# A change to a kernel

A Trainium2 kernel in Tile for eight cores. Each change is traced through the code before it is run; then its result is given, and at the end why.

## The inputs

From the reference program:

~~~python
D_MODEL = 2048
BATCH = 1
SEQ = 256
DEPTH = 1
MLA_HEADS = 16
MLA_QK_DIM = 128
MLA_V_DIM = 128
MLA_Q_RANK = 512
MLA_KV_RANK = 256
IDX_HEADS = 16
IDX_DIM = 64
IDX_TOPK_MAX = 256
Q_BLOCK = 128
GLA_HEADS = 4
GLA_KEY_DIM = D_MODEL // 2
GLA_VAL_DIM = D_MODEL
GLA_GATE_RANK = 16
GLA_GATE_TAU = 16.0
GLA_CHUNK = 64
FFN_HIDDEN = -(-8 * D_MODEL // (3 * 256)) * 256
N_MIXERS = 2
DEEPNORM_ALPHA = (2 * DEPTH) ** 0.25
DEEPNORM_BETA = (8 * DEPTH) ** -0.25
NORM_EPS = 1e-5
kernel_name = "hybrid_dsa_gla_deepnorm"
_drawn_inputs = setup_float32
def setup_float32(seed: int = 0) -> dict:
    key = jax.random.key(0)
    ks = iter(jax.random.split(key, 64))
    def nrm(shape, scale):
        return jax.random.normal(next(ks), shape, jnp.float32) * scale
    def gain(n):
        return 1.0 + nrm((n,), 0.02)
    D, F = D_MODEL, FFN_HIDDEN
    beta = DEEPNORM_BETA
    inp = {"x": nrm((BATCH, SEQ, D), 1.0)}
    inp["l0_w_in"] = nrm((D, MLA_Q_RANK + MLA_KV_RANK + IDX_DIM + IDX_HEADS), D ** -0.5)
    inp["l0_q_norm"] = gain(MLA_Q_RANK)
    inp["l0_kv_norm"] = gain(MLA_KV_RANK)
    inp["l0_w_uq"] = nrm((MLA_Q_RANK, MLA_HEADS * MLA_QK_DIM), MLA_Q_RANK ** -0.5)
    inp["l0_w_qidx"] = nrm((MLA_Q_RANK, IDX_HEADS * IDX_DIM), MLA_Q_RANK ** -0.5)
    inp["l0_w_uk"] = nrm((MLA_HEADS, MLA_QK_DIM, MLA_KV_RANK), MLA_KV_RANK ** -0.5)
    inp["l0_w_uv"] = nrm((MLA_HEADS, MLA_KV_RANK, MLA_V_DIM), MLA_KV_RANK ** -0.5)
    inp["l0_w_out"] = nrm((MLA_HEADS * MLA_V_DIM, D), beta * (MLA_HEADS * MLA_V_DIM) ** -0.5)
    inp["l0_ln1_g"] = gain(D)
    inp["l0_ln1_b"] = nrm((D,), 0.02)
    inp["l0_ffn_gate"] = nrm((D, F), D ** -0.5)
    inp["l0_ffn_up"] = nrm((D, F), D ** -0.5)
    inp["l0_ffn_down"] = nrm((F, D), beta * F ** -0.5)
    inp["l0_ln2_g"] = gain(D)
    inp["l0_ln2_b"] = nrm((D,), 0.02)
    inp["l1_w_in"] = nrm((D, 2 * GLA_KEY_DIM + 2 * GLA_VAL_DIM + GLA_GATE_RANK), D ** -0.5)
    inp["l1_w_gk_up"] = nrm((GLA_GATE_RANK, GLA_KEY_DIM), GLA_GATE_RANK ** -0.5)
    inp["l1_b_gk"] = nrm((GLA_KEY_DIM,), 0.1)
    inp["l1_head_norm"] = gain(GLA_VAL_DIM // GLA_HEADS)
    inp["l1_w_out"] = nrm((GLA_VAL_DIM, D), beta * GLA_VAL_DIM ** -0.5)
    inp["l1_ln1_g"] = gain(D)
    inp["l1_ln1_b"] = nrm((D,), 0.02)
    inp["l1_ffn_gate"] = nrm((D, F), D ** -0.5)
    inp["l1_ffn_up"] = nrm((D, F), D ** -0.5)
    inp["l1_ffn_down"] = nrm((F, D), beta * F ** -0.5)
    inp["l1_ln2_g"] = gain(D)
    inp["l1_ln2_b"] = nrm((D,), 0.02)
    return inp
def setup_float32(seed=0):
    import zlib
    import numpy as np
    out = dict(_drawn_inputs(seed))
    spreads = {}
    factors = {'l0_q_norm': 5.219,
     'l0_kv_norm': 8.0,
     'l0_ln1_g': 2.674,
     'l0_ln1_b': 2.734,
     'l0_ln2_g': 2.791,
     'l0_ln2_b': 2.75}
    for name, (base, spread) in spreads.items():
        noise = np.random.default_rng([zlib.crc32(name.encode()), seed]).standard_normal(out[name].shape)
        drawn = base * np.exp(spread * noise) if base else spread * noise
        out[name] = __import__('jax').numpy.asarray(drawn.astype(out[name].dtype))
    for name, factor in factors.items():
        out[name] = (out[name] * factor).astype(out[name].dtype)
    return out
def setup_inputs():
    return {k: jnp.asarray(v).astype(jnp.bfloat16) for k, v in setup_float32(0).items()}
~~~

## The kernel

This version passes the check below. Parts that the changes do not touch are left out, as marked.

~~~python
from contextlib import ExitStack
import concourse.bass as bass
import concourse.masks as masks
from concourse import mybir
BF = mybir.dt.bfloat16
F32 = mybir.dt.float32
I32 = mybir.dt.int32
ACT = mybir.ActivationFunctionType
ALU = mybir.AluOpType
AX = mybir.AxisListType
ENG = mybir.EngineType
ALL = ("core_a", "core_b", "hbm")
EPS = 1e-5
ALPHA = 2.0 ** 0.25
NEG = -1.0e30
P = 106
def input_shard_spec():
    return {
        "l0_w_in": (None, ALL),
        "l0_w_uq": (None, ALL),
        "l0_w_uk": (ALL, None, None),
        "l0_w_uv": (ALL, None, None),
        "l0_w_out": (None, ALL),
        "l0_ffn_gate": (None, ALL),
        "l0_ffn_up": (None, ALL),
        "l0_ffn_down": (ALL, None),
    }
def kernel(tc, ins, outs):
    nc = tc.nc
    V, S, T, GP = nc.vector, nc.scalar, nc.tensor, nc.gpsimd
# ... lines 31 to 33 left out
    with ExitStack() as es:
# ... lines 35 to 38 left out
        def sb(shape, dt, name):
            return pool.tile(shape, dt, name=name)
        def sa(shape, dt, name):
            return pool_a.tile(shape, dt, name=name)
        def bank(name, dt=F32):
            return pp.tile([128, 512 if dt == F32 else 1024], dt, name=name, tag="bank")
        def hold(name, dt=F32):
            return pp.tile([128, 512 if dt == F32 else 1024], dt, name=name, tag="hold", bufs=4)
        ld = nc.sync.dma_start
        OWN = sb([P, 8, 64], BF, "OWN")
        G = [sb([P, 8, 256], BF, f"G{l}") for l in range(2)]
        GS = sb([128, 8, 4], F32, "GS")
        MK = sb([128, 4, 128], BF, "MK")
        O = {g: sb([128, 8, 2, n], BF, f"O{g}") for g, n in (("A", 64), ("B", 128))}
        RG = {g: sb([128, 8, 2, n], BF, f"RG{g}") for g, n in (("A", 64), ("B", 128))}
        OE = [sb([128, 8, 64], BF, f"OE{i}") for i in range(2)]
        RGE = [sb([128, 8, 66], BF, f"RGE{i}") for i in range(2)]
        SR = [sb([128, 8, 2], F32, f"SR{a}") for a in range(2)]
        RES = {g: sb([128, 8, 16], BF, f"RES{g}") for g in "EACD"}
        Y = {g: sb([128, 8, n], BF, f"Y{g}") for g, n in (("H", 256), ("C", 128), ("D", 128))}
        OU = [sb([128, 16, 128], BF, f"OU{a}") for a in range(2)]
# ... lines 60 to 68 left out
        es.enter_context(tc.manual_schedule(engines={ENG.PE, ENG.Pool, ENG.DVE, ENG.Activation, ENG.SP}))
        def bcast(dst, src, **kw):
            sem = sems.pop(0)
            inc = cc.remote_dma_broadcast_einops(dst, src, remote_sem=sem, **kw)
            cc.wait_inc(sem, inc, acquire=[dst])
# ... lines 74 to 84 left out
        idb = sb([128, 128], BF, "idb")
# ... lines 86 to 101 left out
        lnrow = sa([16, 2, 128], BF, "lnrow")
# ... lines 103 to 124 left out
        def warm(n, w=512):
            wp = bank("warm")
            for _ in range(n):
                T.matmul(wp[:, 0:w], junk[:, 0:128], junk[:, 0:w], start=True, stop=True)
        ones_f = sb([128, 128], F32, "ones_f")
# ... lines 130 to 136 left out
        tm = sa([64, 65], F32, "tm")
# ... lines 138 to 147 left out
        def x_tr(a, h):
            for j0, j1, eng in ((0, 5, V.tensor_copy), (5, 8, S.copy)):
                tp = bank("tp", BF)
                for j in range(j0, j1):
                    T.transpose(tp[:, (j - j0) * 128 : (j - j0) * 128 + 128], xv[:, a, h, j], idb[:])
                eng(
                    xT[:, h, j0:j1, a * 128 : a * 128 + 128],
                    tp[:, 0 : (j1 - j0) * 128].rearrange("p (j t) -> p j t", t=128),
                )
        def x_mm(a, h):
            for j in range(8):
                T.matmul(pj[a][:P, 0:128], wi[:, h, j], xT[:, h, j, a * 128 : a * 128 + 128], start=h == 0 and j == 0, stop=h == 1 and j == 7)
        def pay_own(a):
            pv = pj[a][:P, 0:128].rearrange("p (s t) -> p s t", t=16)
            S.mul(pay_o[:, :, 0, a], pv, gcol[:])
            V.scalar_tensor_tensor(out=pay_o[:, :, 1, a], in0=pv, scalar=gcol[:], in1=pay_o[:, :, 0, a], op0=ALU.mult, op1=ALU.subtract)
        def pay_nat(a):
            for l, eng in ((0, S.copy), (1, V.tensor_copy)):
                eng(pay[:, l, a * 128 : a * 128 + 128].rearrange("p (s t) -> p s t", t=16), pay_o[:, :, l, a])
        swp = sa([64, 64], F32, "swp")
# ... lines 168 to 173 left out
        V.tensor_reduce(out=s0[:], in_=idf[:].rearrange("p (q c) -> p c q", q=4), axis=AX.X, op=ALU.add)
# ... lines 175 to 181 left out
        V.tensor_scalar(out=pi[:, 1:2], in0=pi[:, 0:1], scalar1=15, scalar2=None, op0=ALU.bitwise_and)
        V.tensor_scalar(out=pi[:, 2:3], in0=pi[:, 0:1], scalar1=16, scalar2=None, op0=ALU.bitwise_and)
        V.tensor_scalar(out=pi[:, 3:4], in0=pi[:, 0:1], scalar1=32, scalar2=None, op0=ALU.bitwise_and)
        pf = sa([64, 4], F32, "pf")
        V.tensor_copy(pf[:], pi[:])
        V.tensor_scalar(out=pf[:, 0:1], in0=pf[:, 2:3], scalar1=-8.0, scalar2=None, op0=ALU.mult)
        V.scalar_tensor_tensor(out=pf[:, 0:1], in0=pf[:, 3:4], scalar=4.0, in1=pf[:, 0:1], op0=ALU.mult, op1=ALU.add)
        V.tensor_tensor(out=pf[:, 0:1], in0=pf[:, 0:1], in1=pf[:, 1:2], op=ALU.subtract)
# ... lines 190 to 199 left out
        V.tensor_scalar(out=wdm[:], in0=wdm[:], scalar1=pf[:, 0:1], scalar2=0.0, op0=ALU.add, op1=ALU.is_gt)
        bia = sa([64, 128], F32, "bia")
        V.tensor_scalar(out=bia[:], in0=wdm[:, bass.ds(pid_v * (-16) + 112, 128)], scalar1=NEG, scalar2=None, op0=ALU.mult)
# ... lines 203 to 219 left out
        warm(4, 128)
        stp = bank("stp")
        for a in range(2):
            T.matmul(stp[:, 2 * a : 2 * a + 2], sq[:, a * 128 : a * 128 + 128], flg[:], start=True, stop=True)
        spay = sa([128, 4], F32, "spay")
        V.tensor_copy(spay[:], stp[:, 0:4])
        V.tensor_copy(swp[:, 0:32], idf[:64, 32:64])
        V.tensor_copy(swp[:, 32:64], idf[:64, 0:32])
        c16 = sa([16, 16, 8], BF, "c16")
        V.tensor_copy(c16[:], idf[0:16, 0:16].unsqueeze(2).broadcast_to([16, 16, 8]))
        eq8 = sa([128, 8], F32, "eq8")
        V.tensor_reduce(out=eq8[:], in_=idf[:].rearrange("p (c q) -> p q c", c=16), axis=AX.X, op=ALU.add)
        bones = sb([128, 16, 8], F32, "bones")
        V.tensor_scalar(out=bones[:], in0=eq8[:].unsqueeze(1).broadcast_to([128, 16, 8]), scalar1=1.0 / 2048, scalar2=None, op0=ALU.mult)
        ide = sb([128, 130], BF, "ide")
        V.tensor_copy(ide[:, 0:128], idf[:])
        V.memset(ide[:, 128:129], 1.0)
        V.memset(ide[:, 129:130], -1.0)
        idn = sb([128, 128], BF, "idn")
        V.tensor_scalar(out=idn[:], in0=idf[:], scalar1=-1.0, scalar2=None, op0=ALU.mult)
        bcast(GS[:], spay[:], repeat="R p f -> S p R f")
        xo = sa([128, 2, 256], BF, "xo")
        lnown = sa([2, 2, 128], BF, "lnown")
        wo = sb([128, 16, 256], BF, "wo")
        wor = ins["l0_w_out"].rearrange("(h p) c -> p h c", p=128)
# ... lines 245 to 248 left out
        dr = ins["l0_ffn_down"]
        def ld_g(c0, c1, k0, k1):
            d0 = c0 - 64 if c0 >= 64 else 640 + c0
            ld(out=gu[:, k0:k1, d0 : d0 + c1 - c0], in_=gr[:, k0:k1, c0:c1])
        def ld_u(c0, c1, k0, k1):
            ld(out=gu[:, k0:k1, 704 + c0 : 704 + c1], in_=ur[:, k0:k1, c0:c1])
        def hold_g(c, k):
            GP.memset(gu[0:1, k, c : c + 1], 0.0)
        GP.memset(xo[0:1, 0, 0:1], 0.0)
        ld(out=xo[:], in_=xr[:, :, bass.ds(pid_s * 256, 256)])
        for i, n_ in enumerate(("g", "b")):
            ld(out=lnown[:, i], in_=ins[f"l0_ln1_{n_}"][bass.ds(pid_s * 256, 256)].rearrange("(j p) -> j p", p=128))
        ld(out=wuq[:, 0:4], in_=ins["l0_w_uq"][0:424].rearrange("(r p) c -> p r c", p=P))
        ld(out=wuq[0:88, 4], in_=ins["l0_w_uq"][424:512])
        uv = ins["l0_w_uv"].rearrange("h r v -> r h v")
        ld(out=wo[:, 0:8], in_=wor[:, 0:8])
        ld(out=wuv[88:106, 0], in_=uv[0:18])
        ld(out=wuv[:, 1], in_=uv[18:124])
        ld(out=wuv[:, 2], in_=uv[124:230])
        ld(out=wuv[0:26, 3], in_=uv[230:256])
        ld(out=wo[:, 8:16], in_=wor[:, 8:16])
        for k in range(0, 16, 4):
            ld_g(64, 320, k, k + 4)
            if k < 12:
                ld_u(64, 320, k, k + 4)
        wl = sa([P, 2, 4, 32], BF, "wl")
        for l in range(2):
            GP.tensor_tensor(
                out=wl[:, l],
                in0=OWN[:, 7, l * 32 : l * 32 + 32].unsqueeze(1).broadcast_to([P, 4, 32]),
                in1=hsel[:].unsqueeze(2).broadcast_to([P, 4, 32]),
                op=ALU.mult,
            )
        wuk = sa([P, 4, 2, 128], BF, "wuk")
        for hh in range(2):
            tp = bank("tpk", BF)
            for r in range(4):
                T.transpose(tp[:P, r * 128 : r * 128 + 128], wukn[:, hh, r * P : r * P + P], idb[:])
            S.copy(wuk[:, :, hh], tp[:P, 0:512].rearrange("p (r d) -> p r d", r=4))
        kx = [sa([128, 256], BF, f"kx{l}") for l in range(2)]
        def kx_mm(l):
            kxp = bank(f"kxp{l}")
            T.matmul(kxp[:, 0:256], ksel[:].rearrange("p a d -> p (a d)"), G[l][:, 7], start=True, stop=True)
            S.copy(kx[l][:], kxp[:, 0:256])
        qi = [hold("qi0"), hold("qi1")]
        for b in range(2):
            for mm in range(4):
                m = 4 * b + mm
                for l in range(2):
                    for r in range(5):
                        T.matmul(qi[b][:, mm * 32 : mm * 32 + 32], wq[:, r, m * 128 : m * 128 + 128], OWN[:, r, l * 32 : l * 32 + 32], start=mm == 0 and l == 0 and r == 0, stop=l == 1 and r == 4, skip_group_check=True)
                if m == 5:
                    kx_mm(0)
            if b == 0:
                wcp = hold("wcp")
                for l in range(2):
                    T.matmul(wcp[:, 0:4], wl[:, l].rearrange("p a t -> p (a t)"), gsel[:], start=l == 0, stop=l == 1)
            qv = qi[b][:, 0:128].rearrange("p (m t) -> p m t", m=4)
            ms = slice(4 * b, 4 * b + 4)
            V.tensor_copy(bdh[0:64, ms, 0:32], qv[0:64])
            V.tensor_copy(bdh[64:128, ms, 32:64], qv[64:128])
            for e in range(2):
                ps, cs = slice(64 * e, 64 * e + 64), slice(32 * e, 32 * e + 32)
                V.tensor_tensor(out=bdl[ps, ms, cs], in0=qv[ps], in1=bdh[ps, ms, cs], op=ALU.subtract)
        wsel = sa([128, 4, 32], F32, "wsel")
        V.tensor_tensor(
            out=wsel[:],
            in0=s0[:].unsqueeze(1).broadcast_to([128, 4, 32]),
            in1=wcp[:, 0:4].unsqueeze(2).broadcast_to([128, 4, 32]),
            op=ALU.mult,
        )
        kps, qps = [], []
        def k_mm(hh, n0, n1):
            if n0 == 0:
                kps.append(hold("kp"))
            for n in range(n0, n1):
                T.matmul(kps[hh][:, 0:256], wuk[:, n // 2, hh], G[n % 2][:, 4 + n // 2], start=n == 0, stop=n == 7)
        ss = sa([128, 2, 2], F32, "ss")
        rsd = sa([128, 2, 2], F32, "rsd")
        scq = sa([128, 2], F32, "scq")
        dg = sa([128, 2, 128], F32, "dg")
        rls, lgs = [], {}
        def lg_a(g):
            lg = lgs[g] = (hold if g == 3 else bank)("lg")
            for w_ in (bdh, bdl):
                for mm in range(2):
                    T.matmul(lg[64 * mm : 64 * mm + 64, 0:256], w_[:, 2 * g + mm], kx[0][:], start=w_ is bdh, stop=False, skip_group_check=True)
        def lg_b(g):
            lg = lgs[g]
            for mm in range(2):
                T.matmul(lg[64 * mm : 64 * mm + 64, 0:256], bdh[:, 2 * g + mm], kx[1][:], start=False, stop=True, skip_group_check=True)
            rl = sa([128, 256], F32, f"rl{g}")
            rls.append(rl)
            if g % 2 == 0:
                S.activation(rl[:], lg[:, 0:256], ACT.Relu)
            else:
                V.tensor_scalar(out=rl[:], in0=lg[:, 0:256], scalar1=0.0, scalar2=None, op0=ALU.max)
        sc = hold("sc")
        def sc_mm(g):
            for h in range(2):
                T.matmul(sc[:, h * 32 : h * 32 + 32], rls[g][:, h * 128 : h * 128 + 128], wsel[:, g], start=g == 0 and h == 0, stop=g == 3, skip_group_check=True)
        gb = sb([128, 16, 2], BF, "gb")
        lno = sb([128, 2, 2], F32, "lno")
        lna = sb([128, 2, 2], F32, "lna")
        xg = sb([128, 2, 256], F32, "xg")
        xres = sb([128, 2, 256], F32, "xres")
        nab = sb([128, 2, 6, 2], F32, "nab")
        g2b2 = sb([128, 2, 128], BF, "g2b2")
        def vecs0():
            S.copy(lno[:].rearrange("p i m -> p (i m)"), tpl[:, 32:36])
            S.mul(lna[:].rearrange("p i m -> p (i m)"), tpl[:, 32:36], ALPHA)
            S.copy(gb[:], tpl[:, 0:32].rearrange("p (i k) -> p k i", i=2))
            for m in range(2):
                S.copy(RGE[m][:, :, 64:66], gb[:].rearrange("p (r m) c -> p r m c", m=2)[:, :, m])
        def vecs1():
            for m in range(2):
                S.mul(xg[:, m], tpx[:, m * 256 : m * 256 + 256], lna[:, 0, m : m + 1])
        def vecs2():
            S.mul(xres[:], tpx[:, 0:512].rearrange("p (m t) -> p m t", m=2), ALPHA)
        V.tensor_reduce(out=ss[:].rearrange("p a c -> p (a c)"), in_=GS[:].rearrange("p r c -> p c r"), axis=AX.X, op=ALU.add)
        lg_a(0)
        kx_mm(1)
        lg_a(1)
        lg_a(2)
# ... lines 373 to 376 left out
        lg_a(3)
        lg_b(3)
        sc_mm(0)
        sc_mm(1)
        sc_mm(2)
        for a in range(2):
            S.mul(dg[:, a], idf[:], rsd[:, a, 1:2])
        S.activation(dum[:], rsd[:, 0, 0:1], ACT.Exp)
        nscq = sa([128, 2], F32, "nscq")
        GP.tensor_scalar(out=scq[:], in0=rsd[:, :, 0], scalar1=128.0 ** -0.5, scalar2=None, op0=ALU.mult)
        GP.tensor_scalar(out=nscq[:], in0=rsd[:, :, 0], scalar1=-(128.0 ** -0.5), scalar2=None, op0=ALU.mult)
        sc_mm(3)
        k_mm(0, 0, 3)
        scs = sa([128, 64], F32, "scs")
        V.tensor_copy(scs[:], sc[:, 0:64])
        wt = bank("wt")
        T.transpose(wt[0:64, 0:128], scs[:], idf[:])
        W = sa([64, 128], F32, "W")
        V.tensor_tensor(out=W[:], in0=wt[0:64, 0:128], in1=bia[:], op=ALU.add)
        k_mm(0, 3, 8)
        tpl = bank("tpl", BF)
        for i in range(2):
            T.transpose(tpl[:, i * 16 : i * 16 + 16], lnrow[:, i], idb[0:16, 0:16])
            T.transpose(tpl[:, 32 + i * 2 : 34 + i * 2], lnown[:, i], idb[0:2, 0:2])
        tpx = bank("tpx", BF)
        for m in range(2):
            for a in range(2):
                T.transpose(tpx[:, m * 256 + a * 128 : m * 256 + a * 128 + 128], xo[:, a, m * 128 : m * 128 + 128], idb[:])
        vecs0()
        vecs1()
        kr = sa([128, 2, 256], F32, "kr")
        S.copy(kr[:, 0], kps[0][:, 0:256])
        Wk = sa([64, 128], F32, "Wk")
        mx = sa([64, 64], F32, "mx")
        def tk_max(i):
            V.max(mx[:, 8 * i : 8 * i + 8], (Wk if i else W)[:])
        def tk_rep(i):
            V.match_replace(out=Wk[:], in_to_replace=mx[:, 8 * i : 8 * i + 8], in_values=(Wk if i else W)[:], imm_value=-3.0e30)
        for i in range(8):
            tk_max(i)
            if i < 7:
                tk_rep(i)
        qh = sa([128, 2, 256], BF, "qh")
        ql = sa([128, 2, 256], BF, "ql")
        kh = sa([128, 2, 256], BF, "kh")
        kl = sa([128, 2, 256], BF, "kl")
        vv = sa([128, 2, 2, 128], BF, "vv")
        e_, r_ = slice(0, 64), slice(64, 256)
        GR = {"E": (0, 64, 0, 64), "A": (64, 64, 64, 128), "B": (128, 128, 0, 256)}
        mxa, nb, su, rs, pe, tpp, pT, op = {}, {}, {}, {}, {}, {}, {}, {}
        for g, (t0, nt, pb, n) in GR.items():
            ps = slice(pb, pb + nt)
            mxa[g] = sa([128, 2], F32, f"mxa{g}")[ps]
            nb[g] = sa([128, 2], F32, f"nb{g}")[ps]
            su[g] = sa([128, 2], F32, f"su{g}")[ps]
            rs[g] = sa([128, 2], F32, f"rs{g}")[ps]
            pe[g] = sa([128, 2, n], BF, f"pe{g}")[ps]
            pT[g] = sa([128, 2, max(n // 128, 1), nt], BF, f"pT{g}")
        mone = sa([64, 2], F32, "mone")
        GP.memset(mone[:], -1.0)
        def k_scale(cs):
            n = cs.stop - cs.start
            GP.tensor_tensor(out=kr[:, :, cs], in0=kr[:, :, cs], in1=rk[:, cs].unsqueeze(1).broadcast_to([128, 2, n]), op=ALU.mult)
        def q_mm(qp, cs, hh, o0, n0=0, n1=10):
            w = cs.stop - cs.start
            for n in range(n0, n1):
                r, l = n // 2, n % 2
                T.matmul(
                    qp[:, o0 : o0 + w],
                    wuq[:, r, hh * 128 : hh * 128 + 128],
                    G[l][:, r, cs],
                    start=o0 == 0 and n == 0,
                    stop=n == 9,
                    skip_group_check=True,
                )
        def q_hi(qp, cs, hs):
            w = cs.stop - cs.start
            S.copy(qh[:, hs, cs], qp[:, 0 : (hs.stop - hs.start) * w].rearrange("p (h t) -> p h t", t=w))
        def q_fix(qp, cs, hs):
            w = cs.stop - cs.start
            for hh in range(hs.start, hs.stop):
                o0 = (hh - hs.start) * w
                T.matmul(qp[:, o0 : o0 + w], idn[:], qh[:, hh, cs], start=False, stop=True, skip_group_check=True)
        def q_lo(qp, cs, hs):
            w = cs.stop - cs.start
            S.copy(ql[:, hs, cs], qp[:, 0 : (hs.stop - hs.start) * w].rearrange("p (h t) -> p h t", t=w))
        def k_lo(cs):
            GP.tensor_tensor(out=kl[:, :, cs], in0=kr[:, :, cs], in1=kh[:, :, cs], op=ALU.subtract)
        def v_mm(a):
            vp = bank("vp")
            for r in range(4):
                T.matmul(vp[:, 0:256], G[0][:, 4 + r, a * 128 : a * 128 + 128], wuv[:, r].rearrange("p h v -> p (h v)"), start=r == 0, stop=r == 3)
            return vp
        def v_ev(a, vp):
            S.mul(vv[:, a].rearrange("p h v -> p (h v)"), vp[:, 0:256], rsd[:, a, 1:2])
        sps = {}
        def sc_hh(g):
            t0, nt, pb, n = GR[g]
            sp = hold(f"sp{g}")
            sps[g] = sp[pb : pb + nt, 0 : 2 * n].rearrange("p (h s) -> p h s", h=2)
            for hh in range(2):
                T.matmul(sps[g][:, hh], qh[:, hh, t0 : t0 + nt], kh[:, hh, 0:n], start=hh == 0, stop=False, skip_group_check=True)
        def sc_rest(g, hs=(0, 1)):
            t0, nt, pb, n = GR[g]
            for hh in hs:
                T.matmul(sps[g][:, hh], ql[:, hh, t0 : t0 + nt], kh[:, hh, 0:n], start=False, stop=False, skip_group_check=True)
                T.matmul(sps[g][:, hh], qh[:, hh, t0 : t0 + nt], kl[:, hh, 0:n], start=False, stop=False, skip_group_check=True)
                if g == "E":
                    T.matmul(sps[g][:, hh], idb[:, 0:64], cm[:], start=False, stop=hh == 1, skip_group_check=True)
        def sc_qk(g):
            sc_hh(g)
            sc_rest(g)
        def sm_max(g):
            V.tensor_reduce(out=mxa[g], in_=sps[g], axis=AX.X, op=ALU.max)
        def sm_exp(g):
            for hh in range(2):
                sm_exp1(g, hh)
        def sm_exp1(g, hh):
            t0, nt, pb, n = GR[g]
            a = t0 // 128
            if True:
                S.activation(pe[g][:, hh], sps[g][:, hh], ACT.Exp, bias=nb[g][:, hh : hh + 1], scale=scq[pb : pb + nt, a : a + 1], accum_out=su[g][:, hh : hh + 1])
        rkp = bank("rkp")
        for a in range(2):
            T.matmul(rkp[:, a * 128 : a * 128 + 128], ones_f[:], dg[:, a], start=True, stop=True)
        rk = sa([128, 256], F32, "rk")
        S.copy(rk[:], rkp[:, 0:256])
        vecs2()
        k_mm(1, 0, 8)
        S.copy(kr[:, 1], kps[1][:, 0:256])
        def k_hi(cs):
            S.copy(kh[:, :, cs], kr[:, :, cs])
        all_, h0_, h1_ = slice(0, 256), slice(0, 1), slice(1, 2)
        k_scale(e_)
        k_hi(e_)
        k_lo(e_)
        k_scale(r_)
        q0 = hold("qp")
        q_mm(q0, all_, 0, 0)
        q_hi(q0, all_, h0_)
        qe = bank("qe")
        q_mm(qe, e_, 1, 0)
        q_hi(qe, e_, h1_)
        q1 = hold("qp")
        q_mm(q1, r_, 1, 0, 0, 5)
        q_fix(q0, all_, h0_)
        q_lo(q0, all_, h0_)
        q_fix(qe, e_, h1_)
        q_lo(qe, e_, h1_)
        q_mm(q1, r_, 1, 0, 5, 10)
        k_hi(r_)
        k_lo(r_)
        q_hi(q1, r_, h1_)
        sw = bank("sw")
        T.matmul(sw[0:64, 0:64], swp[:], mx[:], start=True, stop=True)
        sc_qk("E")
        V.tensor_tensor(out=tm[:, 0:63], in0=sw[0:64, 62::-1], in1=mx[:, 0:63], op=ALU.min)
        V.tensor_tensor(out=tm[:, 63:64], in0=sw[0:64, 63:64], in1=mx[:, 63:64], op=ALU.max)
        thr = sa([64, 1], F32, "thr")
        V.tensor_reduce(out=thr[:], in_=tm[:], axis=AX.X, op=ALU.max)
        sm_max("E")
        mneg = sa([64, 128], BF, "mneg")
        V.tensor_scalar(out=mneg[:], in0=W[:], scalar1=thr[:], scalar2=NEG, op0=ALU.is_lt, op1=ALU.mult)
        V.tensor_scalar(out=nb["E"], in0=mxa["E"], scalar1=scq[0:64, 0:1], scalar2=-1.0, op0=ALU.mult, op1=ALU.mult)
        vp0 = v_mm(0)
        q_fix(q1, r_, h1_)
        q_lo(q1, r_, h1_)
        vp = v_mm(1)
        sm_exp("E")
        v_ev(0, vp0)
        v_ev(1, vp)
        bcast(MK[:], mneg[:], repeat="R (j p) s -> S (R p) j s", sizes={"j": 4})
        hold_g(768, 12)
        ld_u(64, 320, 12, 16)
        def ld_c2(i, h=True):
            k = 4 * (i % 4)
            if h:
                hold_g(384 if i < 4 else 1152, k)
            if i < 4:
                ld_g(448, 704, k, k + 4)
            else:
                ld_u(448, 704, k, k + 4)
        def sm_mask(g):
            t0, nt, pb, n = GR[g]
            a = t0 // 128
            mkv = MK[:].rearrange("p (h a) s -> p a h s", a=2)[:, a, 0 : a + 1]
            for hh in range(2):
                T.matmul(sps[g][:, hh].rearrange("p (h s) -> p h s", h=a + 1), idb[:, pb : pb + nt], mkv, start=False, stop=hh == 1, skip_group_check=True)
        def sm_nb(g):
            t0, nt, pb, n = GR[g]
            a = t0 // 128
            V.tensor_scalar(out=nb[g], in0=mxa[g], scalar1=scq[pb : pb + nt, a : a + 1], scalar2=-1.0, op0=ALU.mult, op1=ALU.mult)
        def sm_div(g, hh):
            V.reciprocal(rs[g][:, hh : hh + 1], su[g][:, hh : hh + 1])
            V.tensor_scalar(out=pe[g][:, hh], in0=pe[g][:, hh], scalar1=rs[g][:, hh : hh + 1], scalar2=None, op0=ALU.mult)
        def sm_tr(g, hh):
            t0, nt, pb, n = GR[g]
            if g == "B" or hh == 0:
                tpp[g, hh] = (hold if g == "B" else bank)("tpp", BF)
            tp = tpp[g, hh if g == "B" else 0]
            w = min(n, 128)
            ns = max(n // 128, 1)
            o0 = 0 if g == "B" else hh * nt
            for s_ in range(ns):
                T.transpose(tp[0:w, o0 + s_ * nt : o0 + s_ * nt + nt], pe[g][:, hh, s_ * 128 : s_ * 128 + w], idb[pb : pb + nt, pb : pb + nt])
        def sm_pt(g, hh, eng):
            t0, nt, pb, n = GR[g]
            w = min(n, 128)
            if g == "B":
                eng(pT[g][0:w, hh].rearrange("p s t -> p (s t)"), tpp[g, hh][0:w, 0 : n // 128 * nt])
            else:
                eng(pT[g][0:w].rearrange("p h s t -> p (h s t)"), tpp[g, 0][0:w, 0 : 2 * nt])
        def sm_pv(g, hh):
            t0, nt, pb, n = GR[g]
            w = min(n, 128)
            ns = max(n // 128, 1)
            if hh == 0:
                op[g] = bank("op")
            for s_ in range(ns):
                T.matmul(op[g][:, hh * nt : hh * nt + nt], vv[0:w, s_, hh], pT[g][0:w, hh, s_], start=s_ == 0, stop=s_ == ns - 1)
        def sm_out(g, eng):
            nt = GR[g][1]
            oa = sa([128, 2, nt], BF, f"oo{g}")
            eng(oa[:], op[g][:, 0 : 2 * nt].rearrange("p (h t) -> p h t", h=2))
            if g == "E":
                for hh in range(2):
                    bcast(OE[hh][:], oa[:, hh], repeat="R p f -> S p R f")
            else:
                bcast(O[g][:], oa[:], repeat="R p h f -> S p R h f")
        rw = sb([128, 2, 256], BF, "rw")
        r2 = sb([128, 2, 256], BF, "r2")
        mps = {}
        def w_mm(g, ms=(0, 1)):
            nt = GR[g][1]
            mps.setdefault(g, [])
            for m in ms:
                mps[g].append(bank(f"mp{m}"))
            if g == "E":
                for hh in range(2):
                    for m in range(2):
                        for r in range(8):
                            T.matmul(mps[g][m][:, 0:nt], wo[:, 2 * r + hh, m * 128 : m * 128 + 128], OE[hh][:, r], start=hh + r == 0, stop=hh == 1 and r == 7)
                return
            for m in ms:
                for h in range(16):
                    T.matmul(mps[g][m][:, 0:nt], wo[:, h, m * 128 : m * 128 + 128], O[g][:, h // 2, h % 2], start=h == 0, stop=h == 15)
        rgs = {g: sb([128, 2, GR[g][1]], BF, f"rg{g}") for g in GR}
        def rg_ev1(g, m):
            t0, nt, pb, n = GR[g]
            V.scalar_tensor_tensor(out=rgs[g][:, m], in0=mps[g][m][:, 0:nt], scalar=lno[:, 0, m : m + 1], in1=xg[:, m, t0 : t0 + nt], op0=ALU.mult, op1=ALU.add)
        def rg_send_e(m):
            bcast(RGE[m][:, :, 0:64], rgs["E"][:, m], repeat="R p f -> S p R f")
        def rg_send(g):
            bcast(RG[g][:, :, :, 0 : GR[g][1]], rgs[g][:], repeat="R p m f -> S p R m f")
        def rg_ev(g):
            for m in range(2):
                rg_ev1(g, m)
            rg_send(g)
        def rw_ev(g):
            t0, nt, pb, n = GR[g]
            for m in range(2):
                V.tensor_tensor(out=rw[:, m, t0 : t0 + nt], in0=mps[g][m][:, 0:nt], in1=xres[:, m, t0 : t0 + nt], op=ALU.add)
            S.activation(r2[:, :, t0 : t0 + nt], rw[:, :, t0 : t0 + nt], ACT.Square)
        def stats(a):
            st = bank("st")
            for c, src in ((0, rw), (1, r2)):
                for m in range(2):
                    T.matmul(st[:, c : c + 1], src[:, m, a * 128 : a * 128 + 128], ones_b[:], start=m == 0, stop=m == 1)
            sl = sb([128, 2], F32, f"sl{a}")
            V.tensor_copy(sl[:], st[:, 0:2])
            bcast(SR[a][:], sl[:], repeat="R p f -> S p R f")
        V.reciprocal(rs["E"], su["E"])
        V.tensor_tensor(out=pe["E"], in0=pe["E"], in1=rs["E"].unsqueeze(2).broadcast_to([64, 2, 64]), op=ALU.mult)
        sc_qk("A")
        sc_hh("B")
        for hh in range(2):
            sm_tr("E", hh)
        sm_pt("E", 0, S.copy)
        sc_rest("B", (0,))
        for hh in range(2):
            sm_pv("E", hh)
        sc_rest("B", (1,))
        sm_out("E", S.copy)
        hold_g(256, 0)
        ld_g(320, 448, 0, 8)
        sm_mask("A")
        sm_mask("B")
        sm_max("A")
        sm_nb("A")
        sm_exp1("A", 0)
        sm_exp1("A", 1)
        sm_max("B")
        sm_nb("B")
        sm_exp("B")
        accs = {}
        HALF = {"C": slice(0, 64), "D": slice(64, 128), "B": slice(0, 128)}
        def gate_mm(g, i, parts=(0, 1)):
            if g != "A" and parts[0] == 0:
                accs[g, i] = hold("acc")
            acc = accs[g, i] if g != "A" else accs["E", i]
            w, o0 = {"E": (66, 0), "A": (64, 132), "B": (128, 0), "C": (64, 0), "D": (64, 0)}[g]
            if (g, i) == ("E", 0):
                for m in parts:
                    for part in range(2):
                        c0 = 768 * part
                        for r in range(8):
                            T.matmul(acc[:, part * w : part * w + w], gu[:, 2 * r + m, c0 : c0 + 128], RGE[m][:, r], start=part + m + r == 0, stop=m == 1 and r == 7, skip_group_check=True)
                return
            for part in parts if i < 5 else (0,):
                c0 = 768 * part + i * 128
                for k in range(16):
                    rhs = RG["B"][:, k // 2, k % 2, HALF[g]] if g in HALF else RGE[k % 2][:, k // 2] if g == "E" else RG[g][:, k // 2, k % 2]
                    T.matmul(acc[:, o0 + part * w : o0 + part * w + w], gu[:, k, c0 : c0 + 128], rhs, start=k == 0, stop=k == 15)
        w_mm("E")
        warm(2)
        sm_div("A", 0)
        V.reciprocal(rs["A"][:, 1:2], su["A"][:, 1:2])
        rg_ev1("E", 0)
        rg_send_e(0)
        V.tensor_scalar(out=pe["A"][:, 1], in0=pe["A"][:, 1], scalar1=rs["A"][:, 1:2], scalar2=None, op0=ALU.mult)
        rg_ev1("E", 1)
        rg_send_e(1)
        for hh in range(2):
            sm_tr("A", hh)
        V.reciprocal(rs["B"], su["B"])
        sm_pt("A", 0, V.tensor_copy)
        for hh in range(2):
            V.tensor_scalar(out=pe["B"][:, hh], in0=pe["B"][:, hh], scalar1=rs["B"][:, hh : hh + 1], scalar2=None, op0=ALU.mult)
        gp2 = bank("gp2")
        T.matmul(gp2[:, 0:256], c16[:].rearrange("p a b -> p (a b)"), ln2r[:].rearrange("p i n -> p (i n)"), start=True, stop=True)
        for hh in range(2):
            sm_pv("A", hh)
        sm_out("A", S.copy)
        hold_g(256, 8)
        ld_g(320, 448, 8, 16)
        gate_mm("E", 0, (0,))
        for hh in range(2):
            sm_tr("B", hh)
        sm_pt("B", 0, V.tensor_copy)
        sm_pt("B", 1, S.copy)
        gate_mm("E", 0, (1,))
        for hh in range(2):
            sm_pv("B", hh)
        sm_out("B", S.copy)
        rw_ev("E")
        S.copy(g2b2[:], gp2[:, 0:256].rearrange("p (i n) -> p i n", i=2))
        es_a.close()
        pool_b = es.enter_context(tc.sbuf_pool(name="sbb", bufs=1, reuse_waits="tile"))
        def sc_(shape, dt, name, bufs=1):
            return pool_b.tile(shape, dt, name=name, tag=name, bufs=bufs)
# ... lines 727 to 730 left out
        def ln1(a):
            su = sc_([128, 2], F32, f"lsu{a}")
            V.tensor_reduce(out=su[:], in_=SR[a][:].rearrange("p r c -> p c r"), axis=AX.X, op=ALU.add)
            V.tensor_scalar(out=su[:], in0=su[:], scalar1=1.0 / 2048, scalar2=None, op0=ALU.mult)
            nv = sc_([128, 2], F32, f"lnv{a}")
            V.scalar_tensor_tensor(out=nv[:, 0:1], in0=su[:, 0:1], scalar=su[:, 0:1], in1=su[:, 1:2], op0=ALU.mult, op1=ALU.subtract)
            if a == 0:
                S.activation(nv[:, 0:1], nv[:, 0:1], ACT.Abs_reciprocal_sqrt, bias=epsv[:], scale=-1.0)
            else:
                V.tensor_scalar(out=nv[:, 0:1], in0=nv[:, 0:1], scalar1=-1.0, scalar2=EPS, op0=ALU.mult, op1=ALU.add)
                GP.tensor_tensor(out=nv[:, 0:1], in0=nv[:, 0:1], in1=mhalf[:], op=ALU.pow)
            V.tensor_scalar(out=nv[:, 1:2], in0=su[:, 0:1], scalar1=nv[:, 0:1], scalar2=-1.0, op0=ALU.mult, op1=ALU.mult)
            nh = sc_([128, 2], BF, f"lnh{a}")
            V.tensor_copy(nh[:], nv[:])
# ... lines 745 to 747 left out
            for c in range(2):
                V.tensor_scalar(out=d2[:, 0, c], in0=idb[:], scalar1=nv[:, c : c + 1], scalar2=None, op0=ALU.mult)
                V.tensor_scalar(out=d2[:, 1, c], in0=idb[:], scalar1=nl[:, c : c + 1], scalar2=None, op0=ALU.mult)
            return d2
        def ln1_bc(a, d2):
            bp = bank("bp")
            for l in range(2):
                T.matmul(bp[:, 0:256], ones_w[:], d2[:, l].rearrange("p c t -> p (c t)"), start=l == 0, stop=l == 1)
            bc = sc_([128, 2, 128], F32, f"bc{a}")
            S.copy(bc[:], bp[:, 0:256].rearrange("p (c t) -> p c t", c=2))
            lnb.append(bc)
        evq = []
        def gate_ev(g, i, flush=False):
            evq.append(gate_ev1(g, i))
            while len(evq) > (0 if flush else 1):
                evq.pop(0)()
# ... lines 764 to 806 left out
        def resid_send(a, xb):
            for i in range(2):
                bcast(RES["EACD"[2 * a + i]][:], xb[:, i].rearrange("p s m t -> p s (m t)"), rearrange="R p S f -> S p R f")
        ysH = sc_([128, 8, 2, 16, 8], BF, "ysH")
        ysC = sc_([128, 8, 16, 8], BF, "ysC")
        ysD = sc_([128, 8, 16, 8], BF, "ysD")
        def down(yp, ts, b0, b1, k0, k1, first, last, bb=None):
            nt = ts.stop - ts.start
            bb = b0 if bb is None else bb
# ... lines 816 to 825 left out
        def y_ev(eng, ys, yp, b0, b1):
            eng(
                ys[:, :, b0:b1].rearrange("p s b t -> p b s t"),
                yp[:, 0 : (b1 - b0) * 64].rearrange("p (b s t) -> p b s t", s=8, t=8),
            )
        def y_ev_h(eng, yp, b0, b1):
            for g in range(2):
                eng(
                    ysH[:, :, g, b0:b1].rearrange("p s b t -> p b s t"),
                    yp[:, 0 : (b1 - b0) * 128].rearrange("p (b g s t) -> p g b s t", g=2, s=8, t=8)[:, g],
                )
        def ysend(g, ys, b0, b1):
            bcast(Y[g][:, :, 8 * b0 : 8 * b1], ys[:, :, b0:b1].rearrange("p s b t -> p s (b t)"), rearrange="R p S f -> S p R f")
        YG = {"E": ("H", 0, 0, 0), "A": ("H", 128, 0, 1), "C": ("C", 0, 1, 0), "D": ("D", 0, 1, 1)}
# ... lines 840 to 846 left out
        def z_res(g):
            z = zps[g] = bank("z")
            T.matmul(z[:, 0:130], RES[g][:].rearrange("p r f -> p (r f)"), ide[:], start=True, stop=False)
        def z_mm(g):
            y, c0 = YG[g][0:2]
            for r in range(8):
                T.matmul(zps[g][:, 0:130], Y[y][:, r, c0 : c0 + 128], ide[:], start=False, stop=r == 7)
        ysum = {g: sc_([128, 128], BF, f"ysum{g}") for g in "EA"}
        def z_sum_e():
            e1 = sc_([128, 4, 128], F32, "e1")
            GP.tensor_tensor(out=e1[:], in0=Y["H"][:, 0:4, 0:128], in1=Y["H"][:, 4:8, 0:128], op=ALU.add)
            GP.tensor_tensor(out=e1[:, 0:2], in0=e1[:, 0:2], in1=e1[:, 2:4], op=ALU.add)
            GP.tensor_tensor(out=ysum["E"][:], in0=e1[:, 0], in1=e1[:, 1], op=ALU.add)
        def z_sum_a():
            a1 = sc_([128, 128], F32, "a1")
            V.tensor_reduce(out=a1[:], in_=Y["H"][:, :, 128:256].rearrange("p r f -> p f r"), axis=AX.X, op=ALU.add)
            V.tensor_copy(ysum["A"][:], a1[:])
        def z_h(g):
            z_res(g)
            T.matmul(zps[g][:, 0:130], ysum[g][:], ide[:], start=False, stop=True)
        def z_st(g):
            st = zst[g]
            if g in "CD":
                V.tensor_copy(st[:, 128:130], zps[g][:, 128:130])
            else:
                V.tensor_copy(st[:, 0:130], zps[g][:, 0:130])
            zq = sc_([128, 128], F32, f"zq{g}")
            S.activation(zq[:], zps[g][:, 0:128], ACT.Square, accum_out=st[:, 130:131])
        bo = bones[:].rearrange("p a b -> p (a b)")
        def ln2_tz(g, src, nm):
            t = tz[g] = sc_([128, 128], F32, f"tz{g}")
            V.scalar_tensor_tensor(out=t[:], in0=src, scalar=nm, in1=g2b2[:, 0], op0=ALU.add, op1=ALU.mult)
        def ln2_ea():
            mz = bank("mz")
            T.matmul(mz[:, 0:4], bo, stEA[:, :, 128:130], start=True, stop=False, skip_group_check=True)
            T.matmul(mz[:, 4:6], bo, stEA[:, :, 130], start=False, stop=True, skip_group_check=True)
            for i in range(2):
                V.scalar_tensor_tensor(out=var[:, i : i + 1], in0=mz[:, 2 * i : 2 * i + 1], scalar=mz[:, 2 * i + 1 : 2 * i + 2], in1=epsv[:], op0=ALU.mult, op1=ALU.add)
            V.tensor_tensor(out=var[:, 0:2], in0=mz[:, 4:6], in1=var[:, 0:2], op=ALU.add)
            GP.tensor_tensor(out=rst[:, 0:2], in0=var[:, 0:2], in1=mhalf[:].broadcast_to([128, 2]), op=ALU.pow)
            for i, g in enumerate("EA"):
                ln2_tz(g, zst[g][:, 0:128], mz[:, 2 * i + 1 : 2 * i + 2])
        def ln2_a(g):
            mz, mq = hold("mz"), hold("mq")
            T.matmul(mz[:, 0:2], bo, zst[g][:, 128:130], start=True, stop=True)
            T.matmul(mq[:, 0:1], bo, zst[g][:, 130:131], start=True, stop=True)
            i = "EACD".index(g)
            V.scalar_tensor_tensor(out=var[:, i : i + 1], in0=mz[:, 0:1], scalar=mz[:, 1:2], in1=epsv[:], op0=ALU.mult, op1=ALU.add)
            S.activation(rst[:, i : i + 1], mq[:, 0:1], ACT.Abs_reciprocal_sqrt, bias=var[:, i : i + 1])
            ln2_tz(g, zps[g][:, 0:128], mz[:, 1:2])
        def ln2_b(g, i):
            zo = sc_([128, 128], BF, f"zo{g}")
            V.scalar_tensor_tensor(out=zo[:], in0=tz[g][:], scalar=rst[:, i : i + 1], in1=g2b2[:, 1], op0=ALU.mult, op1=ALU.add)
            return zo
        def o_send(g, zo, c0, c1):
            a, p0 = YG[g][2], 64 * YG[g][3]
            bcast(OU[a][p0 : p0 + 64, c0:c1], zo[8 * c0 : 8 * c1], repeat="R (c p) n -> S (R p) c n", sizes={"c": c1 - c0})
        def o_store(a, p0, p1, c0, c1, q_):
            q_.dma_start(
                out=out[0, a * 128 + p0 : a * 128 + p1, 128 * c0 : 128 * c1],
                in_=OU[a][p0:p1, c0:c1].rearrange("p c n -> p (c n)"),
            )
# ... lines 909 to 1032 left out
~~~

## The check

Each version is built for the chip and then run in the instruction-level simulator with its race detector on. The run must end, and the outputs must be finite and agree with the reference within bounds. A version can fail by a data race, a semaphore race, a deadlock, NaN or inf, wrong values, a read of memory that it has not written, or a refusal by the build. The simulator fills memory that was never written with NaN and refuses most reads of bytes that still belong to an earlier tile. Tile gives a tile its slot at its first write; tiles of one tag take their slots in the order in which the code first writes them, while other ready work may be reordered; a deadlock over slots is found when the kernel is built.

## Change 1, to the kernel above

~~~diff
--- before.py
+++ after.py
@@ -267,9 +267,9 @@
         ld(out=wuv[:, 2], in_=uv[124:230])
         ld(out=wuv[0:26, 3], in_=uv[230:256])
         ld(out=wo[:, 8:16], in_=wor[:, 8:16])
-        for k in range(0, 16, 4):
+        for k in range(0, 12, 4):
             ld_g(64, 320, k, k + 4)
-            if k < 12:
+            if k < 8:
                 ld_u(64, 320, k, k + 4)
         wl = sa([P, 2, 4, 32], BF, "wl")
         for l in range(2):
@@ -317,12 +317,10 @@
             in1=wcp[:, 0:4].unsqueeze(2).broadcast_to([128, 4, 32]),
             op=ALU.mult,
         )
-        kps, qps = [], []
-        def k_mm(hh, n0, n1):
-            if n0 == 0:
-                kps.append(hold("kp"))
+        def k_mm(kp, cs, hh, o0, n0=0, n1=8):
+            w = cs.stop - cs.start
             for n in range(n0, n1):
-                T.matmul(kps[hh][:, 0:256], wuk[:, n // 2, hh], G[n % 2][:, 4 + n // 2], start=n == 0, stop=n == 7)
+                T.matmul(kp[:, o0 : o0 + w], wuk[:, n // 2, hh], G[n % 2][:, 4 + n // 2, cs], start=o0 == 0 and n == 0, stop=n == 7, skip_group_check=True)
         ss = sa([128, 2, 2], F32, "ss")
         rsd = sa([128, 2, 2], F32, "rsd")
         scq = sa([128, 2], F32, "scq")
@@ -386,42 +384,31 @@
         GP.tensor_scalar(out=scq[:], in0=rsd[:, :, 0], scalar1=128.0 ** -0.5, scalar2=None, op0=ALU.mult)
         GP.tensor_scalar(out=nscq[:], in0=rsd[:, :, 0], scalar1=-(128.0 ** -0.5), scalar2=None, op0=ALU.mult)
         sc_mm(3)
-        k_mm(0, 0, 3)
+        rkp = bank("rkp")
+        T.matmul(rkp[:, 0:128], ones_f[:], dg[:, 0], start=True, stop=True)
+        e_, r_ = slice(0, 64), slice(64, 256)
+        ke = bank("ke")
+        for hh in range(2):
+            k_mm(ke, e_, hh, 64 * hh)
         scs = sa([128, 64], F32, "scs")
         V.tensor_copy(scs[:], sc[:, 0:64])
         wt = bank("wt")
         T.transpose(wt[0:64, 0:128], scs[:], idf[:])
         W = sa([64, 128], F32, "W")
         V.tensor_tensor(out=W[:], in0=wt[0:64, 0:128], in1=bia[:], op=ALU.add)
-        k_mm(0, 3, 8)
-        tpl = bank("tpl", BF)
-        for i in range(2):
-            T.transpose(tpl[:, i * 16 : i * 16 + 16], lnrow[:, i], idb[0:16, 0:16])
-            T.transpose(tpl[:, 32 + i * 2 : 34 + i * 2], lnown[:, i], idb[0:2, 0:2])
-        tpx = bank("tpx", BF)
-        for m in range(2):
-            for a in range(2):
-                T.transpose(tpx[:, m * 256 + a * 128 : m * 256 + a * 128 + 128], xo[:, a, m * 128 : m * 128 + 128], idb[:])
-        vecs0()
-        vecs1()
-        kr = sa([128, 2, 256], F32, "kr")
-        S.copy(kr[:, 0], kps[0][:, 0:256])
         Wk = sa([64, 128], F32, "Wk")
         mx = sa([64, 64], F32, "mx")
         def tk_max(i):
             V.max(mx[:, 8 * i : 8 * i + 8], (Wk if i else W)[:])
         def tk_rep(i):
             V.match_replace(out=Wk[:], in_to_replace=mx[:, 8 * i : 8 * i + 8], in_values=(Wk if i else W)[:], imm_value=-3.0e30)
-        for i in range(8):
-            tk_max(i)
-            if i < 7:
-                tk_rep(i)
+        kr = sa([128, 2, 256], F32, "kr")
+        rk = sa([128, 256], F32, "rk")
         qh = sa([128, 2, 256], BF, "qh")
         ql = sa([128, 2, 256], BF, "ql")
         kh = sa([128, 2, 256], BF, "kh")
         kl = sa([128, 2, 256], BF, "kl")
         vv = sa([128, 2, 2, 128], BF, "vv")
-        e_, r_ = slice(0, 64), slice(64, 256)
         GR = {"E": (0, 64, 0, 64), "A": (64, 64, 64, 128), "B": (128, 128, 0, 256)}
         mxa, nb, su, rs, pe, tpp, pT, op = {}, {}, {}, {}, {}, {}, {}, {}
         for g, (t0, nt, pb, n) in GR.items():
@@ -496,66 +483,6 @@
             a = t0 // 128
             if True:
                 S.activation(pe[g][:, hh], sps[g][:, hh], ACT.Exp, bias=nb[g][:, hh : hh + 1], scale=scq[pb : pb + nt, a : a + 1], accum_out=su[g][:, hh : hh + 1])
-        rkp = bank("rkp")
-        for a in range(2):
-            T.matmul(rkp[:, a * 128 : a * 128 + 128], ones_f[:], dg[:, a], start=True, stop=True)
-        rk = sa([128, 256], F32, "rk")
-        S.copy(rk[:], rkp[:, 0:256])
-        vecs2()
-        k_mm(1, 0, 8)
-        S.copy(kr[:, 1], kps[1][:, 0:256])
-        def k_hi(cs):
-            S.copy(kh[:, :, cs], kr[:, :, cs])
-        all_, h0_, h1_ = slice(0, 256), slice(0, 1), slice(1, 2)
-        k_scale(e_)
-        k_hi(e_)
-        k_lo(e_)
-        k_scale(r_)
-        q0 = hold("qp")
-        q_mm(q0, all_, 0, 0)
-        q_hi(q0, all_, h0_)
-        qe = bank("qe")
-        q_mm(qe, e_, 1, 0)
-        q_hi(qe, e_, h1_)
-        q1 = hold("qp")
-        q_mm(q1, r_, 1, 0, 0, 5)
-        q_fix(q0, all_, h0_)
-        q_lo(q0, all_, h0_)
-        q_fix(qe, e_, h1_)
-        q_lo(qe, e_, h1_)
-        q_mm(q1, r_, 1, 0, 5, 10)
-        k_hi(r_)
-        k_lo(r_)
-        q_hi(q1, r_, h1_)
-        sw = bank("sw")
-        T.matmul(sw[0:64, 0:64], swp[:], mx[:], start=True, stop=True)
-        sc_qk("E")
-        V.tensor_tensor(out=tm[:, 0:63], in0=sw[0:64, 62::-1], in1=mx[:, 0:63], op=ALU.min)
-        V.tensor_tensor(out=tm[:, 63:64], in0=sw[0:64, 63:64], in1=mx[:, 63:64], op=ALU.max)
-        thr = sa([64, 1], F32, "thr")
-        V.tensor_reduce(out=thr[:], in_=tm[:], axis=AX.X, op=ALU.max)
-        sm_max("E")
-        mneg = sa([64, 128], BF, "mneg")
-        V.tensor_scalar(out=mneg[:], in0=W[:], scalar1=thr[:], scalar2=NEG, op0=ALU.is_lt, op1=ALU.mult)
-        V.tensor_scalar(out=nb["E"], in0=mxa["E"], scalar1=scq[0:64, 0:1], scalar2=-1.0, op0=ALU.mult, op1=ALU.mult)
-        vp0 = v_mm(0)
-        q_fix(q1, r_, h1_)
-        q_lo(q1, r_, h1_)
-        vp = v_mm(1)
-        sm_exp("E")
-        v_ev(0, vp0)
-        v_ev(1, vp)
-        bcast(MK[:], mneg[:], repeat="R (j p) s -> S (R p) j s", sizes={"j": 4})
-        hold_g(768, 12)
-        ld_u(64, 320, 12, 16)
-        def ld_c2(i, h=True):
-            k = 4 * (i % 4)
-            if h:
-                hold_g(384 if i < 4 else 1152, k)
-            if i < 4:
-                ld_g(448, 704, k, k + 4)
-            else:
-                ld_u(448, 704, k, k + 4)
         def sm_mask(g):
             t0, nt, pb, n = GR[g]
             a = t0 // 128
@@ -645,18 +572,111 @@
             sl = sb([128, 2], F32, f"sl{a}")
             V.tensor_copy(sl[:], st[:, 0:2])
             bcast(SR[a][:], sl[:], repeat="R p f -> S p R f")
-        V.reciprocal(rs["E"], su["E"])
-        V.tensor_tensor(out=pe["E"], in0=pe["E"], in1=rs["E"].unsqueeze(2).broadcast_to([64, 2, 64]), op=ALU.mult)
-        sc_qk("A")
-        sc_hh("B")
+        def k_hi(cs):
+            S.copy(kh[:, :, cs], kr[:, :, cs])
+        def k_ev(kp, cs):
+            w = cs.stop - cs.start
+            S.copy(kr[:, :, cs], kp[:, 0 : 2 * w].rearrange("p (h t) -> p h t", t=w))
+        all_, both = slice(0, 256), slice(0, 2)
+        for i in range(3):
+            tk_max(i)
+            tk_rep(i)
+        S.copy(rk[:, e_], rkp[:, e_])
+        k_ev(ke, e_)
+        k_scale(e_)
+        k_hi(e_)
+        k_lo(e_)
+        qe = bank("qe")
+        for hh in range(2):
+            q_mm(qe, e_, hh, 64 * hh)
+        q_hi(qe, e_, both)
+        tpl = bank("tpl", BF)
+        for i in range(2):
+            T.transpose(tpl[:, i * 16 : i * 16 + 16], lnrow[:, i], idb[0:16, 0:16])
+            T.transpose(tpl[:, 32 + i * 2 : 34 + i * 2], lnown[:, i], idb[0:2, 0:2])
+        tpx = bank("tpx", BF)
+        for m in range(2):
+            for a in range(2):
+                T.transpose(tpx[:, m * 256 + a * 128 : m * 256 + a * 128 + 128], xo[:, a, m * 128 : m * 128 + 128], idb[:])
+        kR = hold("kR")
+        k_mm(kR, r_, 0, 0, 0, 3)
+        q_fix(qe, e_, both)
+        q_lo(qe, e_, both)
+        k_mm(kR, r_, 0, 0, 3, 6)
+        sc_qk("E")
+        k_mm(kR, r_, 0, 0, 6, 8)
+        k_mm(kR, r_, 1, 192)
+        rkr = bank("rkr")
+        T.matmul(rkr[:, 0:64], ones_f[:], dg[:, 0, 64:128], start=True, stop=True)
+        T.matmul(rkr[:, 64:192], ones_f[:], dg[:, 1], start=True, stop=True)
+        vp0 = v_mm(0)
+        vecs1()
+        sm_max("E")
+        GP.tensor_scalar(out=nb["E"], in0=mxa["E"], scalar1=nscq[0:64, 0:1], scalar2=None, op0=ALU.mult)
+        sm_exp("E")
+        v_ev(0, vp0)
+        for i in range(3, 6):
+            tk_max(i)
+            if i == 5:
+                V.reciprocal(rs["E"], su["E"])
+            tk_rep(i)
+        S.copy(rk[:, r_], rkr[:, 0:192])
+        k_ev(kR, r_)
+        k_scale(r_)
+        GP.tensor_tensor(out=pe["E"], in0=pe["E"], in1=rs["E"].unsqueeze(2).broadcast_to([64, 2, 64]), op=ALU.mult)
+        qR = hold("qR")
+        q_mm(qR, r_, 0, 0)
         for hh in range(2):
             sm_tr("E", hh)
         sm_pt("E", 0, S.copy)
-        sc_rest("B", (0,))
+        q_mm(qR, r_, 1, 192, 0, 4)
         for hh in range(2):
             sm_pv("E", hh)
-        sc_rest("B", (1,))
         sm_out("E", S.copy)
+        hold_g(768, 8)
+        ld_u(64, 320, 8, 12)
+        ld_g(64, 320, 12, 16)
+        for i in range(6, 8):
+            tk_max(i)
+            if i < 7:
+                tk_rep(i)
+        q_mm(qR, r_, 1, 192, 4, 10)
+        k_hi(r_)
+        k_lo(r_)
+        q_hi(qR, r_, both)
+        vp = v_mm(1)
+        q_fix(qR, r_, both)
+        q_lo(qR, r_, both)
+        v_ev(1, vp)
+        vecs0()
+        vecs2()
+        sw = bank("sw")
+        T.matmul(sw[0:64, 0:64], swp[:], mx[:], start=True, stop=True)
+        V.tensor_tensor(out=tm[:, 0:63], in0=sw[0:64, 62::-1], in1=mx[:, 0:63], op=ALU.min)
+        V.tensor_tensor(out=tm[:, 63:64], in0=sw[0:64, 63:64], in1=mx[:, 63:64], op=ALU.max)
+        thr = sa([64, 1], F32, "thr")
+        V.tensor_reduce(out=thr[:], in_=tm[:], axis=AX.X, op=ALU.max)
+        mneg = sa([64, 128], BF, "mneg")
+        V.tensor_scalar(out=mneg[:], in0=W[:], scalar1=thr[:], scalar2=NEG, op0=ALU.is_lt, op1=ALU.mult)
+        bcast(MK[:], mneg[:], repeat="R (j p) s -> S (R p) j s", sizes={"j": 4})
+        hold_g(768, 12)
+        ld_u(64, 320, 12, 16)
+        def ld_c2(i, h=True):
+            k = 4 * (i % 4)
+            if h:
+                hold_g(384 if i < 4 else 1152, k)
+            if i < 4:
+                ld_g(448, 704, k, k + 4)
+            else:
+                ld_u(448, 704, k, k + 4)
+        sc_qk("A")
+        sc_hh("B")
+        sc_rest("B")
+        w_mm("E")
+        rg_ev1("E", 0)
+        rg_send_e(0)
+        rg_ev1("E", 1)
+        rg_send_e(1)
         hold_g(256, 0)
         ld_g(320, 448, 0, 8)
         sm_mask("A")
@@ -687,15 +707,10 @@
                 for k in range(16):
                     rhs = RG["B"][:, k // 2, k % 2, HALF[g]] if g in HALF else RGE[k % 2][:, k // 2] if g == "E" else RG[g][:, k // 2, k % 2]
                     T.matmul(acc[:, o0 + part * w : o0 + part * w + w], gu[:, k, c0 : c0 + 128], rhs, start=k == 0, stop=k == 15)
-        w_mm("E")
         warm(2)
         sm_div("A", 0)
         V.reciprocal(rs["A"][:, 1:2], su["A"][:, 1:2])
-        rg_ev1("E", 0)
-        rg_send_e(0)
         V.tensor_scalar(out=pe["A"][:, 1], in0=pe["A"][:, 1], scalar1=rs["A"][:, 1:2], scalar2=None, op0=ALU.mult)
-        rg_ev1("E", 1)
-        rg_send_e(1)
         for hh in range(2):
             sm_tr("A", hh)
         V.reciprocal(rs["B"], su["B"])
~~~

### Trace

1. Hunks in order.
   - `gu` loads: the first loop covers gate chunks k 0..12 and up chunks k 0..8.
   - `k_mm` takes a bank, a column slice and an offset.
   - `rkp` shrinks to columns 0:128; a new bank `ke` holds both heads' K for `e_`.
   - The `tpl`/`tpx` transposes, `vecs0()`, `vecs1()` and the top-k loop leave their old place.
   - The block from `rkp` through `ld_c2` is removed.
   - The new block adds tiles `kR`, `rkr`, `qR`, splits top-k 3/3/2, and calls `vecs1()`, then later `vecs0()` and `vecs2()`. `nb["E"]` and the E division go to GpSimd, and the OE broadcasts precede MK.
   - `w_mm("E")` and the RGE sends move ahead of the masks.

2. Are all `gu` chunks still loaded? Gate: trips k=0,4,8 give 0..12, then `ld_g(64, 320, 12, 16)`. Up: k=0,4 give 0..8, then `ld_u(64, 320, 8, 12)` and `ld_u(64, 320, 12, 16)`. `hold_g(768, 8)` writes byte columns that `ld_u(64, 320, 8, 12)` overwrites (704+64=768). Coverage is complete.

3. Do two K groups in one bank disturb each other? In `ke`, hh=0, n=0 has `start=True` (o0=0) and clears the bank's bits. hh=1 begins at column 64 with `start=False`; its bits are clear, so it overwrites, then adds for n=1..7. In `kR` the columns are 0:192 and 192:384, within 512 fp32. `qR` has the same layout. The Trainium skill's PSUM page describes this idiom: one `first_mm` per bank, later groups on disjoint columns. Values agree.

4. `rk` assembly. `rk[:, e_]` comes from `rkp[:, 0:64]`. `rkr[:, 0:64]` comes from `dg[:, 0, 64:128]` and `rkr[:, 64:192]` from `dg[:, 1]`, so `rk[:, 64:256]` gets its 192 columns. The second `start=True` in `rkr` clears bits, not data, and each product is a single matmul. Correct.

5. Do the hold slots cycle? First writes run qi0, wcp, qi1, lg3, sc, kR, spE, qR, spA, spB, then accE0 and the two B transposes. With four slots, kR can use the slot of wcp, freed by `wsel`; spE that of qi1; qR that of lg3, freed by the rl3 evacuation; spA that of sc; spB that of kR after `k_ev(kR, r_)`. Each releasing instruction precedes the need and depends on nothing later. No cycle appears.

6. Do the bank slots cycle? `tpl` is now read only by the late `vecs0()`, and `tpx` finally by `vecs2()`, so both stay live across `sm_tr("E")`. If slots rotated strictly, the E transpose tile could need `tpl`'s slot, whose release on ScalarE stands behind `sm_pt("E", 0, S.copy)`. Slots come from a free pool, however. The kernel's eight banks minus four holds leave at most four here. At that point `rkr` is freed by `S.copy(rk[:, r_], ...)` and `vp0` by `v_ev(0, vp0)`, so two are free for `tpp` and `op`; `vp` follows after `sm_pt`. This closes for four slots; the pool's exact setting is in lines left out.

7. GpSimd operands. `nb["E"]` reads `mxa["E"]` and `nscq[0:64, 0:1]`, both SBUF. `nscq` is `-(128.0 ** -0.5)` times `rsd`, written earlier on GpSimd, equal to the old product by `scq` and -1. The `pe["E"]` multiply touches SBUF only. No PSUM operand reaches GpSimd.

8. Moved helpers and their inputs. `vecs1()` is now called after `vp0 = v_mm(0)`. Its body is `S.mul(xg[:, m], tpx[...], lna[:, 0, m : m + 1])`. `tpx` is transposed just above, so that input exists. Who writes `lna`? The only printed writer is in `vecs0()`: `S.mul(lna[:].rearrange("p i m -> p (i m)"), tpl[:, 32:36], ALPHA)`. The old code ran `vecs0()` directly before `vecs1()`. The new code calls `vecs0()` only after `v_ev(1, vp)`, well past `sm_exp("E")`, `sm_out("E", S.copy)` and the last top-k rounds.

9. Could scheduling rescue that order? Both calls emit ScalarE instructions, ScalarE is in `tc.manual_schedule`, and its queue is strict FIFO by the Trainium skill's PSUM page. Dependencies follow program order too: a read issued before the write becomes write-after-read, which keeps the read first. Could another line write `lna` earlier? `lna = sb([128, 2, 2], F32, "lna")` only creates it, and the new order writes `tpl`, its source, after the left-out lines 373 to 376. No printed line initializes it. The per-partition scale of both `xg` multiplies is therefore memory without a writer, on every core and every schedule.

10. Consequence downstream: `rg_ev1("E", 0)` would read `xg`, and RGE would carry whatever was there. That is later than the bad read itself. `vecs2()` uses only `tpx` and ALPHA, and `lno` and `gb` are written by `vecs0()` before `rg_ev1`, so those are in order.

11. Remaining places. `rs["E"]` is computed at i == 5 after `sm_exp("E")`, whose inputs do not wait on those top-k rounds. `sw` follows `tk_max(7)`, so all 64 columns of `mx` exist. `w_mm("E")` follows the OE sends, and RGE follows `vecs0()`. The sends take semaphores in a new order alike on all cores; the list itself is left out. No further fault shows.

12. Forecast: the first fault met is the read of `lna` in `vecs1()` before `vecs0()` writes it, certain on every schedule. It should be reported as a read of unwritten memory; the NaN it would put in `xg` is the second reading of the same fault.

Verdict before the run: it reads memory that it has not written, or goes out of bounds (chance of passing: 3 in 100).

### Result

The version read memory that it had not written, or went out of bounds.

~~~text
concourse.bass_interp.WorkerFailure: Worker process crashed during simulation: 3 (exit code 1), 6 (exit code 1), 8 (exit code 1)
Worker 3 raised RuntimeError: Attempt to read data for sbuf tensor lna_529 (id: 90) accessed memory that's uninitialized
(The other workers' errors are in this exception's `raised`, and on stderr.)
~~~

## Trying a fix

Step 8 found this fault. The message's lna_529 is the `lna` tile that `vecs1()` reads as the scale of `xg`; worker 3 printed it, while 6 and 8 also crashed. The repair puts `vecs0()` directly before `vecs1()`, supplying `lna` from the finished `tpl` transposes.

~~~diff
--- before.py
+++ after.py
@@ -611,4 +611,5 @@
         T.matmul(rkr[:, 64:192], ones_f[:], dg[:, 1], start=True, stop=True)
         vp0 = v_mm(0)
+        vecs0()
         vecs1()
         sm_max("E")
@@ -649,5 +650,4 @@
         q_lo(qR, r_, both)
         v_ev(1, vp)
-        vecs0()
         vecs2()
         sw = bank("sw")
~~~

ScalarE writes `lna` before either `xg` multiply, and `tpl` is complete by then. `lno`, `gb` and the `RGE` side columns also come earlier, still ahead of their readers. Releasing `tpl` sooner only eases the bank slots, and no new tile or semaphore appears. The remaining risk is a fault that the early stop hid, such as a race among the reordered sends and loads. Chance of passing: 86 in 100.

The patched version passed the check.

The run confirms that the patched version passes the simulator check; it was not run on a chip. The patch cures the fault: both `xg` multiplies now follow a real write of their scale. It gives up only the late place of `vecs0()`: its `gb` and `RGE` copies now stand on ScalarE before `sm_exp("E")`, earlier than their readers need. Another repair would be to call `vecs1()` after the late `vecs0()`, since `xg` is first read by `rg_ev1("E", 0)` in the printed code; that version was not run.

## Why change 1 failed

The deciding rule is that a read of a per-partition scale needs an earlier write; the check's statement gives it. Dependencies follow program order, so a read placed before its only writer is kept first. Before the change, `vecs0()` stood immediately before `vecs1()`, and that order gave the scale its write before the read.

A chip would be harmed: the scale would be whatever those SBUF bytes held, and `xg` feeds `rg_ev1`, hence the values sent in `RGE`.

The trace in hindsight. The forecast was right. Steps 8 and 9 decided it, and both hold.

Step 2's "byte columns" is loose wording: `hold_g(768, 8)` writes one element of `gu`, which `ld_u(64, 320, 8, 12)` overwrites, so its conclusion holds.

Step 6 rested on left-out lines for the bank pool's setting, and step 9's "No printed line initializes it" excluded only printed lines; the message settles the latter. The patched version shows that the `gu` loads, shared PSUM groups, hold slots and GpSimd operands of steps 2 to 5 and 7 meet the check. Its bank slots pass too, with `tpl` released before `sm_exp("E")`. No second fault was named.

To carry over. When a change moves calls of helper functions apart, list every tile each helper reads and confirm that its writer, often inside a sibling helper, is still called earlier.
